# A change to a kernel

A Trainium2 kernel in Tile. Each change is traced through the code before it is run; then its result is given, and at the end why.

## The inputs

From the reference program:

~~~python
D_MODEL = 1024
BATCH = 1
SEQ = 512
DEPTH = 1
HEAD_DIM = 64
Q_BLOCK = 128
A_HEADS = 4
A_PATTERNS = ((128, 1), (512, 4), (2048, 16))
A_GROUPS = 3
A_WIDTH = A_HEADS * HEAD_DIM
B_HEADS = 4
B_WIDTH = B_HEADS * HEAD_DIM
IDX_HEADS = 4
IDX_DIM = 64
TOPK_MAX = 256
C_HEADS = 4
C_WIDTH = C_HEADS * HEAD_DIM
C_LORA_W = 32
C_LORA_A = 32
C_LORA_G = 64
C_LORA_V = 16
C_IN = 3 * C_WIDTH + C_LORA_W + C_LORA_A + C_LORA_G
C_GN_EPS = 64e-5
D_HEADS = 4
D_INNER = D_HEADS * HEAD_DIM
D_GROUPS = 2
D_STATE = 64
D_CONV = 4
D_CHUNK = 128
D_XBC = D_INNER + 2 * D_GROUPS * D_STATE
D_NORM_EPS = 1e-5
N_BRANCH = 4
BRANCH_WIDTH = 256
N_EXPERT_GROUPS = 4
EXPERTS_PER_GROUP = 8
N_EXPERTS = N_EXPERT_GROUPS * EXPERTS_PER_GROUP
TOP_K_EXPERTS = 2
D_EXPERT = 512
MOE_BLOCK = 128
LN_EPS = 1e-5
DEEPNORM_ALPHA = (2 * DEPTH) ** 0.25
DEEPNORM_BETA = (8 * DEPTH) ** -0.25
IN_WIDTH = sum(size for _, size in IN_SEGMENTS)
_first_inputs = first_inputs
_narrow_inputs = first_inputs
def setup_inputs(seed=0):
    out = dict(first_inputs(seed))
    for name, value in second_inputs(seed + 1).items():
        if name != "x":
            out[name + "_2"] = value
    return out
def setup_inputs(seed=0):
    import zlib
    import numpy as np
    out = dict(_drawn_inputs(seed))
    spreads = {}
    factors = {'ctx_2': 8.0,
     'c_ctx_2': 5.579,
     'b_ada_2': 8.0,
     'g_attn_2': 8.0,
     'w_in_2': 3.884,
     'g_qa_2': 8.0,
     'w_uq_2': 8.0,
     'g_kva_2': 8.0,
     'w_ukv_2': 6.491,
     'g_mla_q_2': 8.0,
     'g_mla_k_2': 8.0,
     'g_na_q_2': 8.0,
     'g_na_k_2': 8.0,
     'rpb_2': 8.0,
     'w_mla_o_2': 6.539,
     'w_na_o_2': 4.628,
     'w_out_2': 3.965,
     'g_mlp_2': 6.758}
    for name, (base, spread) in spreads.items():
        noise = np.random.default_rng([zlib.crc32(name.encode()), seed]).standard_normal(out[name].shape)
        drawn = base * np.exp(spread * noise) if base else spread * noise
        out[name] = jnp.asarray(drawn.astype(out[name].dtype))
    for name, factor in factors.items():
        out[name] = (out[name] * factor).astype(out[name].dtype)
    return out
~~~

## The kernel

This version passes the check below. Parts that the changes do not touch are left out, as marked.

~~~python
import math
from contextlib import ExitStack
import numpy as np
import concourse.bass as bass
import concourse.tile as tile
from concourse import mybir
F32 = mybir.dt.float32
F32R = mybir.dt.float32r
I32 = mybir.dt.int32
U32 = mybir.dt.uint32
AF = mybir.ActivationFunctionType
OP = mybir.AluOpType
AX = mybir.AxisListType
D = 1024
T = 512
# ... lines 16 to 19 left out
def ap_of(t, offset, dims):
    return bass.AP(tensor=t.tensor, offset=t.offset + offset, ap=[list(d) for d in dims])
def make_consts():
# ... lines 23 to 47 left out
    t = np.arange(T)
    c["reset"] = np.broadcast_to((t % 64 != 0).astype(np.float32), (P, T)).copy()
# ... lines 50 to 76 left out
def pack_pv(I):
    col = lambda v: np.asarray(v).reshape(-1, 128).T
# ... lines 79 to 87 left out
def pack_pv2(I):
    out = []
    for l in range(2):
        col = lambda n: np.asarray(I[n])[l].reshape(-1, 128).T
# ... lines 92 to 96 left out
def pack_rope_gains(I):
    out = []
    for l in range(2):
        row = []
        for n in ("g_mla_q_2", "g_mla_k_2"):
            g = np.asarray(I[n])[l][64:96]
            row += [g, g[_SWAP]]
        out.append(np.concatenate(row))
# ... lines 105 to 121 left out
def rope_tables():
    f = (np.float32(10000.0) ** (-np.arange(8, dtype=np.float32) / np.float32(8))).astype(np.float32)
    p = np.arange(T).reshape(4, 128)
    ar = (p % 8).astype(np.float32)[:, :, None] * f
    ac = (p // 8).astype(np.float32)[:, :, None] * f
    C = np.concatenate([np.cos(ar), np.cos(ar), np.cos(ac), np.cos(ac)], 2)
# ... lines 128 to 133 stand in the diff
        nc = self.nc
        self.uid = 0
# ... lines 136 to 144 left out
        self.pp = es.enter_context(self.tc.tile_pool(name=self.nm("ps"), bufs=1, space=bass.MemoryType.PSUM))
    def nm(self, s):
        self.uid += 1
        return f"{s}_{self.uid}"
    def ps(self, tag="mm", shape=(128, 512)):
        b = self.ps_bufs[tag]
        return self.pp.tile(list(shape), F32, name=self.nm("p" + tag), tag=tag, bufs=b)
    def mm(self, out, lhsT, rhs, start, stop):
        self.nc.tensor.matmul(out, lhsT, rhs, start=start, stop=stop)
    def load_w(self, src2d, n0, n, kc=None, k0=0):
        if kc is None:
            kc = src2d.shape[0] // 128
        raw = self.wp.tile([128, kc, n], F32, name=self.nm("wr"), tag="wr", bufs=self.wr_bufs)
        self.nc.sync.dma_start(raw, src2d[k0:k0 + kc * 128, n0:n0 + n].rearrange("(c p) n -> p c n", p=128))
        return raw
    def split_w(self, raw, eng="sv"):
        kc, n = raw.shape[1], raw.shape[2]
        hi = self.wp.tile([128, kc, n], F32R, name=self.nm("wh"), tag="wh", bufs=self.wh_bufs)
        lo = self.wp.tile([128, kc, n], F32R, name=self.nm("wl"), tag="wl", bufs=self.wh_bufs)
# ... lines 164 to 169 left out
    def weights(self, src2d, n0, n, kc=None, k0=0):
        return self.split_w(self.load_w(src2d, n0, n, kc, k0))
# ... lines 172 to 178 left out
    def form_b(self, out, w, c0, m, x, kcs, tok):
        n = len(kcs)
        for i, k in enumerate(kcs):
            self.mm3(out, (w[0][:, i, c0:c0 + m], w[1][:, i, c0:c0 + m]),
                     (x[0][:, k, tok], x[1][:, k, tok]), i == 0, i == n - 1)
    def form_a(self, out, x, kcs, tok, w, c0, m):
        n = len(kcs)
        for i, k in enumerate(kcs):
# ... lines 187 to 191 left out
    def t512(self, dt=F32, shape=(128, 512)):
        return self.tpool.tile(list(shape), dt, name=self.nm("t"), tag="t512", bufs=self.t_bufs)
    def t1024(self, shape=(128, 1024), dt=F32):
        return self.tpool.tile(list(shape), dt, name=self.nm("t"), tag="t1024", bufs=self.t2_bufs)
    def small(self, shape, dt=F32, bufs=6):
        w = int(np.prod(shape[1:]))
        tag = "s8" if w <= 8 else "s32" if w <= 32 else "s128"
        return self.tpool.tile(list(shape), dt, name=self.nm("s"), tag=tag, bufs={"s8": 24, "s32": 12, "s128": 6}[tag])
    def block1_load(self, bp):
        nc, A = self.nc, self.A
# ... lines 202 to 204 left out
        w = sum(n for _, n in _PV)
# ... lines 206 to 211 left out
    def block1_xt(self, bp):
        nc, A = self.nc, self.A
        xh = bp.tile([128, 8, T], F32R, name="xth")
        xl = bp.tile([128, 8, T], F32R, name="xtl")
        xn = [self.t1024() for _ in range(4)]
# ... lines 217 to 224 left out
        self.win = A["w_in"][0]
    def proj_b(self, w, c0, m=128):
        p = self.ps()
        self.form_b(p[:m], w, c0, m, self.x, range(8), slice(0, T))
        return p
    def branch_c(self, ob):
        nc, pv, b = self.nc, self.pv, self.b
        V, S = nc.vector, nc.scalar
        lw = self.bp.tile([128, 256], F32, name="lora_w")
        nc.sync.dma_start(lw[0:32], self.A["c_w2"][0])
        nc.sync.dma_start(lw[32:64], self.A["c_a2"][0])
        nc.sync.dma_start(lw[64:128], self.A["c_g2"][0])
        def mixed(w, c0, j):
            p = self.proj_b(w, c0)
            raw = self.t512()
            S.copy(raw, p)
            d = self.t512()
            V.tensor_sub(d[:, 1:], raw[:, :T - 1], raw[:, 1:])
            V.tensor_scalar(d[:, 0:1], raw[:, 0:1], -1.0, None, op0=OP.mult)
            o = self.t512()
            V.scalar_tensor_tensor(o, d, pv["mu"][:, j:j + 1], raw, op0=OP.mult, op1=OP.add)
            return o
# ... lines 247 to 252 stand in the diff
        S.activation(act[64:128], lor[64:128], AF.Sigmoid)
        rkv = [[None] * 3 for _ in range(2)]
        for s in range(3):
# ... lines 256 to 263 stand in the diff
        cs = slice(128 * p, 128 * p + 128)
        col = lambda n: pv[n][:, p:p + 1]
        t512 = self.t512
        ch = lambda t: t.rearrange("p (c l) -> p c l", l=64)
        pu = self.ps("at")
        self.mm(pu, lw[0:32, cs], act[0:32], True, True)
        sg = t512()
        S.activation(sg, pu, AF.Sigmoid, bias=col("w0"))
        pa = self.ps("at")
        self.mm(pa, lw[32:64, cs], act[32:64], True, True)
        a = t512()
        S.activation(a, pa, AF.Sigmoid, bias=col("a0"))
        cum = t512()
        V.tensor_tensor_scan(cum, b["reset"], sg, 0.0, op0=OP.mult, op1=OP.add)
        W = t512()
        S.activation(W, cum, AF.Exp, scale=-EM05)
        Wi = t512()
        S.activation(Wi, cum, AF.Exp, scale=EM05)
        V.tensor_sub(sg, cum, sg)
        Wp = t512()
        S.activation(Wp, sg, AF.Exp, scale=-EM05)
        wr = t512()
# ... lines 286 to 291 stand in the diff
        S.activation(sq, kkr, AF.Square)
        pn = self.ps("at")
# ... lines 294 to 302 left out
        V.scalar_tensor_tensor(km, km, 1.0, k, op0=OP.add, op1=OP.mult)
# ... lines 304 to 308 left out
        Bh, Kh, BW, KW = t512(), t512(), t512(), t512()
        V.tensor_mul(Bh, bb, Wi)
# ... lines 311 to 316 stand in the diff
        self.mm(pb, b["blk1"], rkk, True, True)
        bonus = t512()
        V.tensor_mul(bonus, pb, v)
        units = [(h, c) for c in range(8) for h in range(2)]
        hs = lambda h: slice(64 * h, 64 * h + 64)
# ... lines 322 to 343 left out
        def prod(lhsT, rhs):
            p_ = p864()
# ... lines 346 to 352 stand in the diff
        GT, RB = GB[:, :, 0:64], GB[:, :, 64:128]
        T1, TT = t864(), t864()
        V.tensor_tensor(T1, pg, u8(b["lev1n"]), op=OP.mult)
        V.tensor_tensor(T1, T1, u8(b["id64"]), op=OP.add)
# ... lines 357 to 365 stand in the diff
                T2 = t864()
                V.tensor_add(T2, T1, E)
                T1 = T2
# ... lines 369 to 374 stand in the diff
            p_ = self.ps("at").rearrange("p (c x) -> p c x", x=128)
            for c in range(4 * half, 4 * half + 4):
                for h in range(2):
# ... lines 378 to 383 stand in the diff
        V.tensor_tensor(PT, u8(b["id64"]), ch(W)[:, :, 63:64].to_broadcast([128, 8, 64]), op=OP.mult)
        V.tensor_tensor(PT, PT, prod(M1, BWn), op=OP.add)
# ... lines 386 to 388 left out
            self.mm(ph[hs(h), c], KWn[hs(h), c], Vn[hs(h), c], False, True)
        H = t864()
# ... lines 391 to 396 stand in the diff
            sn = self.small([128, 64])
            V.tensor_add(sn, pc, H[:, c])
            St.append(sn)
        py = p864()
        for h, c in units:
            if c:
# ... lines 403 to 408 stand in the diff
        self.mm(pm, b["blk1"], Y, True, True)
        V.scalar_tensor_tensor(Y, pm, -1.0 / 64, Y, op0=OP.mult, op1=OP.add)
# ... lines 411 to 415 left out
        S.activation(rs, pvr, AF.Sqrt, scale=1.0 / 64, bias=self.eps[64e-5])
# ... lines 417 to 421 left out
        self.mm(pg2, lw[64:128, cs], act[64:128], True, True)
        V.tensor_tensor(Y, Y, pg2, op=OP.mult)
        ob(p, Y)
    def branch_d(self, ob):
        nc, pv, b = self.nc, self.pv, self.b
        V, S = nc.vector, nc.scalar
        t512 = self.t512
        sel = b["sel"].rearrange("p (a x) -> p a x", x=128)
        selh = b["selh"].rearrange("p (a x) -> p a x", x=128)
        w = self.weights(self.win, 5060, 4)
        pd = self.ps()
        self.form_b(pd[0:4], w, 0, 4, self.x, range(8), slice(0, T))
        dt = t512()
        u, e, q = t512(), t512(), t512()
        R = slice(0, 4)
        V.tensor_scalar(u[R], pd[R], pv["dtb"][R], None, op0=OP.add)
        V.tensor_scalar(e[R], u[R], -1.0, None, op0=OP.mult)
        V.tensor_tensor(e[R], u[R], e[R], op=OP.min)
        S.activation(e[R], e[R], AF.Exp)
        V.tensor_scalar(q[R], e[R], 1.0, None, op0=OP.add)
        S.activation(dt[R], q[R], AF.Ln)
        V.tensor_scalar(q[R], q[R], 1.0, None, op0=OP.subtract)
        z = t512()
        V.tensor_scalar(z[R], q[R], 0.0, None, op0=OP.is_equal)
# ... lines 446 to 450 left out
        V.scalar_tensor_tensor(dt[R], u[R], 0.0, q[R], op0=OP.max, op1=OP.add)
# ... lines 452 to 454 left out
        cs = t512()
        V.tensor_scalar(u[R], dt[R], al[R], None, op0=OP.mult)
# ... lines 457 to 462 stand in the diff
        tok = self.small([128, 4, 3, 4])
        pt = self.ps("tr")
        for c in range(4):
            for i, src in enumerate((dt, cs, ce)):
# ... lines 467 to 470 left out
        def conv(w, c0, j):
            p = self.proj_b(w, c0)
# ... lines 473 to 476 left out
            for k in (2, 1, 0):
                s = 3 - k
                V.scalar_tensor_tensor(o[:, s:], raw[:, :T - s], pv["cw"][:, 4 * k + j:4 * k + j + 1], o[:, s:],
                                       op0=OP.mult, op1=OP.add)
            r = t512()
            S.activation(r, o, AF.Silu)
            return r
# ... lines 484 to 490 stand in the diff
            p = self.proj_b(w, 128 * g)
            z_ = t512()
# ... lines 493 to 503 left out
        for g in range(2):
            xd, xe = t512(), t512()
            p = nat(xT[g])
            V.tensor_tensor(hv(xd), hv(p), tok[:, :, 0, 2 * g:2 * g + 2][:, :, :, None].to_broadcast([128, 4, 2, 64]), op=OP.mult)
# ... lines 508 to 513 stand in the diff
            G = slice(64 * g, 64 * g + 64)
            for c in range(4):
                k = slice(128 * c, 128 * c + 128)
# ... lines 517 to 521 left out
        for h in range(4):
            p = self.ps("at")
            self.mm(p, selh[R, h], cs[R], True, True)
            d = t512()
            v3 = lambda t: t.rearrange("p (c l) -> p c l", c=4)
            V.tensor_tensor(v3(d), v3(p), tok[:, :, 1, h:h + 1].to_broadcast([128, 4, 128]), op=OP.subtract)
            V.tensor_scalar(d, d, 0.0, None, op0=OP.min)
            V.tensor_tensor(v3(d), v3(d), b["triu"][:, None, :].to_broadcast([128, 4, 128]), op=OP.add)
# ... lines 530 to 535 stand in the diff
            self.mm(p, sel[R, a], cs[R], True, True)
            e_ = t512()
            S.activation(e_, p, AF.Exp)
# ... lines 539 to 543 left out
        for c in range(3):
            k = slice(128 * c, 128 * c + 128)
            p = self.ps("tr", (128, 128))
            for g in range(2):
                G = slice(64 * g, 64 * g + 64)
# ... lines 549 to 552 left out
            else:
                for a in range(2):
                    V.scalar_tensor_tensor(n[:, 64 * a:64 * a + 64], st[-1][:, 64 * a:64 * a + 64],
                                           Ed[a][:, 128 * c + 127:128 * c + 128], p[:, 64 * a:64 * a + 64],
# ... lines 557 to 562 stand in the diff
                k = slice(128 * c, 128 * c + 128)
                for a in range(2):
                    o_ = slice(64 * a, 64 * a + 64)
# ... lines 566 to 580 left out
            ob(g, y)
# ... lines 582 to 589 left out
    def attend(self, P, heads, nk, vals, out, q):
        kt = nk // 128
        per = 4 // kt
        for i0 in range(0, len(heads), per):
            hh = heads[i0:i0 + per]
            pt = self.ps("tr")
            for i, h in enumerate(hh):
# ... lines 597 to 602 left out
            for i, h in enumerate(hh):
# ... lines 604 to 607 left out
    def branch_a(self, ob):
        nc, b = self.nc, self.b
        V, S = nc.vector, nc.scalar
        sel = b["sel"].rearrange("p (a x) -> p a x", x=128)
        O, NM, L = [], [], []
        R = slice(0, 4)
        for g in range(3):
            qk = []
            for s in range(2):
                w = self.weights(self.win, 768 * s + 256 * g, 256)
                ts = []
                for p in range(2):
                    ps = self.proj_b(w, 128 * p)
                    t = self.t512()
                    if g == 0:
                        S.copy(t, ps)
                    else:
# ... lines 625 to 630 stand in the diff
            Vn = self.values_a(w, tiles)
# ... lines 632 to 637 stand in the diff
                sb = self.t1024((128, 4, 256))[:, :, :nk]
                q = slice(128 * n, 128 * n + 128)
                for par in range(2):
                    hs = slice(64 * par, 64 * par + 64)
# ... lines 642 to 665 left out
        V.tensor_tensor(lo[R], NM[0][R], NM[1][R], op=OP.min)
        V.tensor_tensor(lo[R], lo[R], NM[2][R], op=OP.min)
# ... lines 668 to 677 left out
        for p in range(2):
# ... lines 679 to 684 left out
            ob(p, O[0][p])
    def branch_b(self, ob):
        nc, b = self.nc, self.b
        V, S = nc.vector, nc.scalar
        iq = []
        w = self.weights(self.win, 3072, 256)
        for p in range(2):
# ... lines 692 to 697 stand in the diff
        nc.sync.dma_start(raw[:, :, 64:132], src)
        w = self.split_w(raw)
        ik = self.t512()
        S.copy(ik, self.proj_b(w, 0))
        iw = self.small([128, 4, 4])
        pw = self.ps("tr").rearrange("p (a x) -> p a x", a=4)
        for n in range(4):
            self.form_a(pw[:, n, 0:4], self.x, range(8), slice(128 * n, 128 * n + 128), w, 128, 4)
        V.tensor_copy(iw, pw[:, :, 0:4])
        qk = []
        for s in range(2):
            w = self.weights(self.win, 2304 + 256 * s, 256)
            ts = []
            for p in range(2):
                t = self.t512()
# ... lines 713 to 723 stand in the diff
            bias = self.t512()
            if n == 0:
                V.tensor_copy(bias[:, 0:128], b["tril"])
            else:
                sc = self.t512()
                for h in range(4):
                    hs = slice(64 * (h % 2), 64 * (h % 2) + 64)
# ... lines 731 to 738 left out
                V.tensor_add(sc[:, diag], sc[:, diag], b["tril"])
                m8 = self.small([128, 8])
# ... lines 741 to 746 stand in the diff
            for h in range(4):
                hs = slice(64 * (h % 2), 64 * (h % 2) + 64)
# ... lines 749 to 763 left out
        for p in range(2):
            ob(p, out[p])
    def row_bcast(self, pool, src, n, name):
# ... lines 767 to 791 stand in the diff
        for i in range(2):
            V.bn_stats(st[:, i], x[:, 512 * i:512 * i + 512])
# ... lines 794 to 799 left out
        V.tensor_scalar(out, x, rs, nm, op0=OP.mult, op1=OP.add)
        V.tensor_mul(out, out, g)
        V.tensor_add(out, out, b)
    def out_ln1(self, mh, ml, x1d, x1):
        nc, A = self.nc, self.A
        V = nc.vector
        xs = [self.t1024() for _ in range(4)]
        for t in range(4):
            nc.sync.dma_start(xs[t], A["x"][0, t * 128:(t + 1) * 128, :])
        for jj in range(4):
            w = self.weights(A["w_out"][0], 256 * jj, 256)
            for t in range(0, 4, 2):
                p = self.ps().rearrange("p (a x) -> p a x", a=2)
                for i in range(2):
                    self.form_a(p[:, i], (mh, ml), range(8), slice(128 * (t + i), 128 * (t + i) + 128), w, 0, 256)
                    cs = slice(256 * jj, 256 * jj + 256)
                    V.scalar_tensor_tensor(xs[t + i][:, cs], xs[t + i][:, cs], ALPHA, p[:, i], op0=OP.mult, op1=OP.add)
        g = self.t1024()
        nc.sync.dma_start(g, ap_of(A["ln1_g"], 0, [[0, 128], [1, D]]))
        b = self.t1024()
        nc.sync.dma_start(b, ap_of(A["ln1_b"], 0, [[0, 128], [1, D]]))
# ... lines 821 to 823 left out
    def routing(self, rp, x1, rt):
        nc, A = self.nc, self.A
        V, S = nc.vector, nc.scalar
        tl = lambda shape, name, dt=F32: rp.tile(list(shape), dt, name=name)
# ... lines 828 to 832 left out
        nc.sync.dma_start(br[:, 0:4], ap_of(A["r_group_b"], 0, [[0, 128], [1, 4]]))
        nc.sync.dma_start(br[:, 4:36], ap_of(A["r_expert_b"], 0, [[0, 128], [1, 32]]))
# ... lines 835 to 881 left out
        V.tensor_tensor(r4, r4, den.to_broadcast([128, 4, 2]), op=OP.mult)
        ek = tl([128, 4, 2], "ek")
        V.scalar_tensor_tensor(ek, gi[:, :, 0:1].to_broadcast([128, 4, 2]), 8.0, ei[:, :, 0:2], op0=OP.mult, op1=OP.add)
        oh = tl([128, 2, 4, 32], "oh")
        for k in range(2):
            V.tensor_tensor(oh[:, k], iota[:, None, 0:32].to_broadcast([128, 4, 32]),
                            ek[:, :, k:k + 1].to_broadcast([128, 4, 32]), op=OP.is_equal)
        oa = tl([128, 4, 32], "oa")
        V.tensor_add(oa, oh[:, 0], oh[:, 1])
# ... lines 891 to 900 left out
        for k in range(2):
            V.tensor_tensor(w[:, k], pf[:, :, 0:32], oh[:, k], op=OP.mult)
# ... lines 903 to 906 left out
        V.tensor_scalar(nov, cnt, 64.0, None, op0=OP.is_gt)
        V.tensor_scalar(dv, pos, 64.0, None, op0=OP.is_ge)
# ... lines 909 to 914 left out
        for k in range(2):
            V.tensor_tensor(w[:, k], ovs[:, None, :].to_broadcast([128, 4, 32]), oh[:, k], op=OP.mult)
# ... lines 917 to 919 left out
        V.tensor_scalar(isov, dv, 1.0, None, op0=OP.min)
        V.scalar_tensor_tensor(so, so, 31.0, dv, op0=OP.add, op1=OP.add)
        V.tensor_sub(so, so, ek)
        V.tensor_tensor(so, so, isov, op=OP.mult)
# ... lines 924 to 931 left out
        V.tensor_scalar(ge, dd, 0.0, None, op0=OP.is_ge)
        V.scalar_tensor_tensor(oc, dd, 1.0, ge, op0=OP.is_le, op1=OP.mult)
        V.tensor_tensor(dd, dd, oc, op=OP.mult)
        par, s128 = tl([128, 4, 2], "par"), tl([128, 4, 2], "s128")
        V.tensor_reduce(par, dd, axis=AX.X, op=OP.add)
        V.scalar_tensor_tensor(s128, par, 64.0, pm, op0=OP.mult, op1=OP.add)
# ... lines 938 to 976 left out
        V.tensor_tensor(b1, bc(ovs), bi, op=OP.is_le)
        V.tensor_tensor(b2, bc(ov), bi, op=OP.is_gt)
# ... lines 979 to 985 left out
    def experts(self, mp, idx, io, ie, x1d, yd):
        nc, A, tc = self.nc, self.A, self.tc
        V, S = nc.vector, nc.scalar
# ... lines 989 to 995 left out
        def ffn(xg, es_, rows, to):
# ... lines 997 to 1004 left out
            for name in ("e_gate", "e_up"):
                p = self.ps()
                for h in range(2):
                    w = [wtile(name, e, h) for e in es_]
                    for k in range(4):
                        for i in range(n):
                            o = slice(64 * i, 64 * i + 64)
                            self.mm(p[o], xt[:, 4 * h + k, o], w[i][:, k], h == 0 and k == 0, h == 1 and k == 3)
                pgu.append(p)
            s = mp.tile([128, 512], F32, name=self.nm("sg"), tag="s2", bufs=4)
# ... lines 1015 to 1021 left out
            py = [self.ps("at") for _ in range(2)]
            for h in range(2):
                w = [wtile("e_down", e, h) for e in es_]
                for f in range(2):
                    for half in range(2):
                        for i in range(n):
                            o = slice(64 * i, 64 * i + 64)
                            self.mm(py[half][o], ht[:, 2 * h + f, o], w[i][:, f, 512 * half:512 * half + 512],
                                    h == 0 and f == 0, h == 1 and f == 1)
            y = mp.tile([128, D], F32, name=self.nm("y"), tag="x4", bufs=6)
            for half in range(2):
                V.tensor_copy(y[:rows, 512 * half:512 * half + 512], py[half][:rows])
            nc.gpsimd.indirect_dma_start(out=yd, out_offset=bass.IndirectOffsetOnAxis(ap=to, axis=0),
                                         in_=y[:rows], in_offset=None, bounds_check=2 * T - 1, oob_is_err=False)
        for i in range(16):
            xg = mp.tile([128, D], F32, name=self.nm("xg"), tag="x4", bufs=6)
# ... lines 1038 to 1040 left out
            yield
        tab, eid = tc.dram_tile([64, 2, 16], I32, name="ovtab"), tc.dram_tile([1, 16], I32, name="oveid")
# ... lines 1043 to 1045 left out
        with tc.For_i(0, nb, 1) as b:
# ... lines 1047 to 1051 left out
            xg = mp.tile([64, D], F32, name=self.nm("xg"), tag="x4", bufs=6)
# ... lines 1053 to 1055 left out
    def combine(self, mp, rt, x1d, yd, x2):
        nc, A = self.nc, self.A
        V = nc.vector
        tl = lambda w, dt=F32: mp.tile([128, w], dt, name=self.nm("cb"), tag="x4" if w == D else f"cb{w}", bufs=6 if w == D else 4)
        g, b = tl(D), tl(D)
        nc.sync.dma_start(g, ap_of(A["ln2_g"], 0, [[0, 128], [1, D]]))
        nc.sync.dma_start(b, ap_of(A["ln2_b"], 0, [[0, 128], [1, D]]))
        for m in range(4):
# ... lines 1064 to 1069 left out
            for k in range(2):
                y = tl(D)
# ... lines 1072 to 1074 left out
    def block2_load(self, gp):
        nc, A = self.nc, self.A
        w = sum(n for _, n in _PV2)
# ... lines 1078 to 1087 left out
        self.gtd = self.tc.dram_tile([2, 2, 2, D], F32, name="gtd")
# ... lines 1089 to 1091 left out
    def ada(self, l):
        nc, A = self.nc, self.A
        V, S = nc.vector, nc.scalar
        wa = A["w_ada_2"][l]
        cv = self.cvec.rearrange("p (k v) -> p k v", v=2)
        for part in (1, 0, 2, 4, 3, 5):
            p = self.ps()
            for h in range(4):
                w = self.load_w(wa, D * part, D, kc=2, k0=256 * h)
                for i in range(2):
# ... lines 1102 to 1114 stand in the diff
                    self.tp(pt[:, 2 * k:2 * k + 2], row[0:2, 128 * k:128 * k + 128])
                j = 2 * (part // 3) + (1 - part % 3)
                dst = self.modc[:, l, :, j].rearrange("p v k -> p k v")
                src = pt[:, 0:16].rearrange("p (k v) -> p k v", v=2)
                if part % 3 == 1:
                    g = self.pv2[l]["ga" if part < 3 else "gm"]
                    V.scalar_tensor_tensor(dst, src, 1.0, g[:, :, None].to_broadcast([128, 8, 2]), op0=OP.add, op1=OP.mult)
                else:
                    V.tensor_copy(dst, src)
            yield
# ... lines 1125 to 1129 left out
    def norm_mod(self, xs, a, sh):
        V, S = self.nc.vector, self.nc.scalar
        nt = len(xs)
        xn = []
        for x in xs:
            y, ss = self.t1024(), self.small([128, 1])
            S.activation(y, x, AF.Square, accum_out=ss)
            r = self.rstd([128, 1], ss, D)
# ... lines 1138 to 1153 left out
    def fb(self, w, c0, x, nt, kcs=range(8), m=128):
        p = self.ps()
        n = len(kcs)
        for i, k in enumerate(kcs):
# ... lines 1158 to 1160 left out
    def fa(self, out, x, t, w, c0, m, kcs=range(8)):
        n = len(kcs)
        s = slice(128 * t, 128 * t + 128)
        for i, k in enumerate(kcs):
            X = (x[0][k // 2][:, k % 2, s], x[1][k // 2][:, k % 2, s])
            self.mm3(out, X, (w[0][:, i, c0:c0 + m], w[1][:, i, c0:c0 + m]), i == 0, i == n - 1)
    def lora(self, l, col, nch, gain, h, nt):
        V, S = self.nc.vector, self.nc.scalar
        N = 128 * nt
        hi, lo, sq = [], [], []
        for jj in range(nch // 2):
            w = self.weights(self.w2in[l], col + 256 * jj, 256)
            hi.append(self.t1024((128, 2, N), F32R))
            lo.append(self.t1024((128, 2, N), F32R))
            for i in range(2):
                p = self.fb(w, 128 * i, h, nt)
                g = gain[:, 2 * jj + i:2 * jj + i + 1]
# ... lines 1178 to 1197 left out
    def mla_qkv(self, l, h, nt, ctx, want_q):
        nc, A, V, S = self.nc, self.A, self.nc.vector, self.nc.scalar
        pv = self.pv2[l]
        rg = self.small([128, 4, 32])
        nc.sync.dma_start(rg, ap_of(A["ropeg"][l], 0, [[0, 128], [1, 128]]))
        hv = lambda t: t[:, 0:768].rearrange("p (h x) -> p h x", h=8)
        sw = lambda ap: ap.rearrange("p h (a s x) -> p h a s x", a=2, s=2)
        def rope_tab(t, k):
            if ctx:
                return None
            cg, sg = self.small([128, 1, 32]), self.small([128, 1, 32])
            V.tensor_tensor(cg[:, 0], self.rope[:, t, 0], rg[:, 2 * k], op=OP.mult)
            V.tensor_tensor(sg[:, 0], self.rope[:, t, 1], rg[:, 2 * k + 1], op=OP.mult)
            return cg, sg
        def rope(dst, src, tab, k, n):
# ... lines 1213 to 1215 left out
            cg, sg = tab
            a, b = self.t512()[:, 0:32 * n].rearrange("p (h x) -> p h x", h=n), self.t512()[:, 0:32 * n].rearrange("p (h x) -> p h x", h=n)
            V.tensor_tensor(a, src, cg.to_broadcast([128, n, 32]), op=OP.mult)
            for i in range(2):
                V.tensor_tensor(sw(b)[:, :, :, i], sw(src)[:, :, :, 1 - i],
                                sw(sg)[:, :, :, i].to_broadcast([128, n, 2, 8]), op=OP.mult)
            V.tensor_add(dst, a, b)
        Q = None
        if want_q:
            cq, rq = self.lora(l, 2048, 6, pv["gqa"], h, nt)
            mq = [self.t1024() for _ in range(nt)]
            for jj in range(3):
                w = self.weights(A["w_uq_2"][l], 256 * jj, 256)
                for t in range(nt):
                    p = self.ps()
                    self.fa(p[:, 0:256], cq, t, w, 0, 256, range(6))
                    S.activation(mq[t][:, 256 * jj:256 * jj + 256], p[:, 0:256], AF.Copy, scale=rq[:, t:t + 1])
            Q = [self.t1024((96, 2, 128 * nt)) for _ in range(4)]
# ... lines 1234 to 1244 left out
        wr = self.weights(self.w2in[l], 3072, 32)
# ... lines 1246 to 1252 left out
        w = self.split_w(self.load_w(A["w_ukv_2"][l], 0, D))
        K = [self.t1024((96, 1024 // (128 * nt), 128 * nt)) for _ in range(8 * 128 * nt // 1024)]
        Vt = [self.t512() for _ in range(nt)]
# ... lines 1256 to 1279 left out
    def na_qkv(self, l, h, nt, want_q):
        A, V, S = self.A, self.nc.vector, self.nc.scalar
        pv = self.pv2[l]
        N = 128 * nt
        out = []
        for s, g in ((0, "nq"), (1, "nk")):
# ... lines 1286 to 1288 left out
            tiles = [self.t1024((128, 2, N)) for _ in range(2)]
            for jj in range(2):
                w = self.weights(self.w2in[l], 3104 + 512 * s + 256 * jj, 256)
                for t in range(nt):
# ... lines 1293 to 1301 left out
                    self.heads_t(lambda i: xn[:, 128 * i:128 * i + 128], pv[g],
                                 lambda i: tiles[jj][:, :, 128 * t:128 * t + 128], 0, 2, 2)
            out.append(tiles)
        Vt = [self.t512() for _ in range(nt)]
        for jj in range(2):
            w = self.weights(self.w2in[l], 3104 + 1024 + 256 * jj, 256)
            for t in range(nt):
                p = self.ps()[:, 0:256]
                self.fa(p, h, t, w, 0, 256)
                S.copy(Vt[t][:, 256 * jj:256 * jj + 256], p)
# ... lines 1312 to 1331 left out
        V, S = self.nc.vector, self.nc.scalar
        l = self.small([128, 1])
        V.tensor_scalar(m, m, -scale, None, op0=OP.mult)
        S.activation(P, src, AF.Exp, scale=scale, bias=m, accum_out=l)
        V.reciprocal(l, l)
        V.tensor_scalar(P, P, l, None, op0=OP.mult)
    def mla_attention(self, Q, keys, vals, nt):
        V, S = self.nc.vector, self.nc.scalar
        nk = sum(n for _, n in keys)
        y = [self.t1024((128, 2, 128 * nt)) for _ in range(2)]
        for pr in range(4):
            for t in range(nt):
                Ps = []
                for h in (2 * pr, 2 * pr + 1):
                    p = self.ps("s", (128, 1024))
                    o = 0
                    for tiles, n in keys:
                        per = 1024 // n
                        k0 = 0
                        while k0 < n:
# ... lines 1352 to 1364 left out
    def na_attention(self, l, Q, K, Vt, Vs, Kc, Vc):
        nc, A, V, S = self.nc, self.A, self.nc.vector, self.nc.scalar
        y = [self.t1024((128, 2, T)) for _ in range(2)]
        for pr in range(4):
# ... lines 1369 to 1373 left out
            for t in range(4):
                Ps = []
                w0 = _WSTART[t]
                for i in range(2):
                    hs = slice(64 * i, 64 * i + 64)
# ... lines 1379 to 1393 left out
    def na_dense(self, Q, K, Vt, nt):
        V, S = self.nc.vector, self.nc.scalar
        nk = 128 * nt
        y = [self.t1024((128, 2, nk)) for _ in range(2)]
        for pr in range(4):
            for t in range(nt):
                Ps = []
                for i in range(2):
                    hs = slice(64 * i, 64 * i + 64)
# ... lines 1403 to 1419 left out
    def gate_rows(self, l, which, v):
        g = self.t1024()
        self.nc.sync.dma_start(g, ap_of(self.gtd[l, which, v], 0, [[0, 128], [1, D]]))
        return g
    def merge2(self, l, h, ys, xs, v):
        A, V, S = self.A, self.nc.vector, self.nc.scalar
        nt = len(xs)
        N = 128 * nt
# ... lines 1428 to 1430 left out
        for jj in range(4):
            mh.append(self.t1024((128, 2, N), F32R))
            ml.append(self.t1024((128, 2, N), F32R))
            acc = [None, None]
            for b in range(2):
                wg = self.weights(self.w2in[l], D * b + 256 * jj, 256)
                wy = self.weights(wo[b], 256 * jj, 256)
                for i in range(2):
                    sg = self.t512()[:, 0:N]
                    S.activation(sg, self.fb(wg, 128 * i, h, nt), AF.Sigmoid)
                    p = self.fb(wy, 128 * i, Y[b], nt, range(4))
                    V.tensor_tensor(sg, sg, p, op=OP.mult)
                    if b == 0:
                        acc[i] = sg
                    else:
                        V.tensor_add(sg, sg, acc[i])
                        self.split(mh[-1][:, i], ml[-1][:, i], sg)
        gt = self.gate_rows(l, 0, v)
        for jj in range(4):
            w = self.weights(A["w_out_2"][l], 256 * jj, 256)
            cs = slice(256 * jj, 256 * jj + 256)
            for t in range(nt):
# ... lines 1453 to 1455 left out
                V.tensor_tensor(u, p, gt[:, cs], op=OP.mult)
                V.tensor_add(xs[t][:, cs], xs[t][:, cs], u)
    def mlp(self, l, h, xs, v):
        A, V, S = self.A, self.nc.vector, self.nc.scalar
        nt = len(xs)
        N = 128 * nt
        acc = [self.t1024() for _ in range(nt)]
        for kb in range(4):
            hh, hl = [], []
            for jj in range(4):
                w = self.weights(A["w_ff1_2"][l], D * kb + 256 * jj, 256)
# ... lines 1467 to 1474 left out
            for jj in range(4):
                w = self.weights(A["w_ff2_2"][l], 256 * jj, 256, kc=8, k0=D * kb)
                cs = slice(256 * jj, 256 * jj + 256)
                for t in range(nt):
                    p = self.ps()[:, 0:256]
                    self.fa(p, (hh, hl), t, w, 0, 256)
                    if kb == 0:
                        S.copy(acc[t][:, cs], p)
                    else:
                        V.tensor_tensor(acc[t][:, cs], acc[t][:, cs], p, op=OP.add)
        gt = self.gate_rows(l, 1, v)
        for t in range(nt):
            V.tensor_mul(acc[t], acc[t], gt)
            V.tensor_add(xs[t], xs[t], acc[t])
    def context(self, kvd):
        nc, A = self.nc, self.A
        xs = [self.t1024() for _ in range(2)]
# ... lines 1492 to 1541 left out
    def kv_dram(self):
        out = []
        for l in range(2):
            d = {}
            for k, p, w in (("K", 96, 1024), ("V", 128, 512), ("NK", 128, 512), ("NV", 128, 512)):
                d[k] = [self.tc.dram_tile([p, w], F32, name=f"kv{k}{l}{i}") for i in range(2)]
            out.append(d)
        return out
def build(tc, A, out):
    nc = tc.nc
    with ExitStack() as es:
        k = Kernel(tc, A, es)
        gp = es.enter_context(tc.tile_pool(name="gp", bufs=1))
        k.block2_load(gp)
        k.w2in = A["w_in_2"]
        x1d = tc.dram_tile([T, D], F32, name="x1d")
# ... lines 1558 to 1567 stand in the diff
            with tc.tile_pool(name="xp1", bufs=1) as xp:
                k.block1_load(k.bp)
# ... lines 1570 to 1582 stand in the diff
                for j in range(8):
                    k.split(mh[:, j], ml[:, j], acc[j])
                x1 = [k.t1024() for _ in range(4)]
                k.out_ln1(mh, ml, x1d, x1)
        with ExitStack() as ph:
# ... lines 1588 to 1592 left out
            x1 = [rp.tile([128, D], F32, name=f"x1_{t}") for t in range(4)]
# ... lines 1594 to 1596 left out
            for _ in k.experts(mp, idx, io, ie, x1d, yd):
                pass
            x2 = [mp.tile([128, D], F32, name=f"x2_{t}") for t in range(4)]
# ... lines 1600 to 1602 left out
        with ExitStack() as ph:
            k.psum(ph, mm=2, tr=2, s=2)
            rp = ph.enter_context(tc.tile_pool(name="rope", bufs=1))
            k.rope = rp.tile([128, 4, 2, 32], F32, name="rope")
            nc.sync.dma_start(k.rope, A["rope"])
# ... lines 1608 to 1616 stand in the diff
                nc.sync.dma_start(xs[t], x2d[128 * t:128 * t + 128, :])
            for l in range(2):
# ... lines 1619 to 1622 left out
_DIRECT = ["x", "w_in", "c_w2", "c_a2", "c_g2", "w_branch", "w_out", "ln1_g", "ln1_b", "r_group", "r_group_b", "r_expert",
           "r_expert_b", "e_gate", "e_up", "e_down", "ln2_g", "ln2_b", "ctx_2", "w_ada_2", "b_ada_2", "w_in_2", "w_uq_2",
# ... lines 1625 to 1627 left out
def kernel(**inputs):
    import concourse.bacc as _bacc
    from concourse.bass_utils import run_bass_kernel_spmd as _run
    nc = _bacc.Bacc("TRN2", target_bir_lowering=False, num_devices=1)
    data = {n: np.asarray(inputs[n]) for n in _DIRECT}
# ... lines 1633 to 1639 left out
    out = nc.dram_tensor("out_0_dram", (1, T, D), F32, kind="ExternalOutput").ap()
# ... lines 1641 to 1644 left out
~~~

## The check

Each version is built for the chip and then run in the instruction-level simulator with its race detector on. The run must end, and the outputs must be finite and agree with the reference within bounds. A version can fail by a data race, a semaphore race, a deadlock, NaN or inf, wrong values, a read of memory that it has not written, or a refusal by the build. The simulator fills memory that was never written with NaN and refuses most reads of bytes that still belong to an earlier tile. Tile gives a tile its slot at its first write; tiles of one tag take their slots in the order in which the code first writes them, while other ready work may be reordered; a deadlock over slots is found when the kernel is built.

## Change 1, to the kernel above

~~~diff
--- before.py
+++ after.py
@@ -128,6 +128,27 @@
     S = np.concatenate([-np.sin(ar), np.sin(ar), -np.sin(ac), np.sin(ac)], 2)
     return np.ascontiguousarray(np.stack([C, S], 2).transpose(1, 0, 2, 3).astype(np.float32))
 ROPE = rope_tables()
+def run(g):
+    try:
+        while True:
+            next(g)
+    except StopIteration as e:
+        return e.value
+def weave(main, fill, k):
+    owed = 0.0
+    while True:
+        try:
+            next(main)
+        except StopIteration as e:
+            return e.value
+        owed += k
+        while owed >= 1:
+            owed -= 1
+            next(fill, None)
+        yield
+def chain(*gens):
+    for g in gens:
+        yield from g
 class Kernel:
     def __init__(self, tc, A, es):
         self.tc, self.nc, self.A, self.es = tc, tc.nc, A, es
@@ -247,6 +268,7 @@
         base = 3396
         w = self.weights(self.win, base + 768, 128)
         lor = mixed(w, 0, 6)
+        yield
         act = self.t512()
         S.activation(act[0:32], lor[0:32], AF.Tanh)
         V.tensor_copy(act[32:64], lor[32:64])
@@ -256,8 +278,8 @@
             w = self.weights(self.win, base + 256 * s, 256)
             for p in range(2):
                 rkv[p][s] = mixed(w, 128 * p, 2 * s + p)
-        for p in range(2):
-            self.branch_c_pair(p, *rkv[p], act, lw, ob)
+            yield
+        yield from weave(self.branch_c_pair(0, *rkv[0], act, lw, ob), self.branch_c_pair(1, *rkv[1], act, lw, ob), 1)
     def branch_c_pair(self, p, r, k, v, act, lw, ob):
         nc, pv, b = self.nc, self.pv, self.b
         V, S = nc.vector, nc.scalar
@@ -286,6 +308,7 @@
         V.tensor_sub(ch(wr), ch(cum)[:, :, 63:64].to_broadcast([128, 8, 64]), ch(cum))
         Wr = t512()
         S.activation(Wr, wr, AF.Exp, scale=-EM05)
+        yield
         kkr = t512()
         V.tensor_scalar(kkr, k, col("kk"), None, op0=OP.mult)
         sq = t512()
@@ -311,6 +334,7 @@
         V.tensor_mul(Kh, km, Wi)
         V.tensor_mul(BW, bb, Wr)
         V.tensor_mul(KW, km, Wr)
+        yield
         rkk = t512()
         V.scalar_tensor_tensor(rkk, r, col("rk"), km, op0=OP.mult, op1=OP.mult)
         pb = self.ps("at")
@@ -346,7 +370,9 @@
             for h, c in units:
                 self.mm(p_[hs(h), c], lhsT[hs(h), c], rhs[hs(h), c], True, True)
             return p_
+        yield
         GB, AK = ab(Bh), ab(Kh)
+        yield
         pg = prod(AR[:, 0], ch(Bh))
         u8 = lambda ap: ap[:, None, :].to_broadcast([128, 8, 64])
         lev = b["lev"].rearrange("p (a x) -> p a x", x=64)
@@ -357,9 +383,11 @@
         V.tensor_tensor(TT, GT, u8(lev[:, 0]), op=OP.mult)
         V.tensor_tensor(TT, TT, u8(b["id64"]), op=OP.add)
         for l in range(1, 6):
+            yield
             NT, P1 = t864(), t864()
             V.tensor_tensor(NT, GT, u8(lev[:, l]), op=OP.mult)
             S.copy(P1, prod(NT, T1))
+            yield
             ET = prod(P1, TT)
             if l < 5:
                 E = prod(TT, P1)
@@ -369,6 +397,7 @@
             TT2 = t864()
             V.tensor_add(TT2, TT, ET)
             TT = TT2
+        yield
         S.copy(X[:, :, 1, :], prod(AK[:, :, 0:64], Vn))
         M = self.t1024((128, 8, 128))
         for half in range(2):
@@ -378,6 +407,7 @@
                     self.mm(p_[hs(h), c - 4 * half], TT[hs(h), c], X[hs(h), c].rearrange("p a x -> p (a x)"), True, True)
             S.copy(M[:, 4 * half:4 * half + 4], p_)
         M1, M2 = M[:, :, 0:64], M[:, :, 64:128]
+        yield
         Q = t864()
         V.tensor_tensor(Q, prod(M1, RB), AR[:, 1], op=OP.add)
         PT = t864()
@@ -391,6 +421,7 @@
         S.copy(H, ph)
         St = [None, H[:, 0]]
         for c in range(1, 7):
+            yield
             pc = self.ps("tr", (128, 64))
             for h in range(2):
                 self.mm(pc[hs(h)], PT[hs(h), c], St[c][hs(h)], True, True)
@@ -403,6 +434,7 @@
                 self.mm(py[hs(h), c], St[c][hs(h)], Q[hs(h), c], True, False)
             self.mm(py[hs(h), c], M2[hs(h), c], RB[hs(h), c], c == 0, False)
             self.mm(py[hs(h), c], Vn[hs(h), c], AK[hs(h), c, 64:128], False, True)
+        yield
         Y = t512()
         S.copy(ch(Y), py)
         pm = self.ps("at")
@@ -457,6 +489,7 @@
         for c in range(4):
             k = slice(128 * c, 128 * c + 128)
             V.tensor_tensor_scan(cs[R, k], self.c["ones"][R], u[R, k], 0.0, op0=OP.mult, op1=OP.add)
+        yield
         ce = t512()
         c4 = lambda t: t[R].rearrange("p (c l) -> p c l", l=128)
         V.tensor_sub(c4(ce), c4(cs)[:, :, 127:128].to_broadcast([4, 4, 128]), c4(cs))
@@ -484,7 +517,9 @@
         w1 = self.weights(self.win, 4548, 256)
         w2 = self.weights(self.win, 4804, 256)
         xT = [conv(w1, 0, 0), conv(w1, 128, 1)]
+        yield
         bT, cT = conv(w2, 0, 2), conv(w2, 128, 3)
+        yield
         w = self.weights(self.win, 4292, 256)
         zs = []
         for g in range(2):
@@ -508,6 +543,7 @@
             V.tensor_tensor(hv(xe), hv(xd), dte[:, :, 2 * g:2 * g + 2][:, :, :, None].to_broadcast([128, 4, 2, 64]), op=OP.mult)
             Xd.append(xd)
             Xe.append(xe)
+        yield
         SC = []
         for g in range(2):
             p = self.ps("at")
@@ -530,6 +566,7 @@
             S.activation(d, d, AF.Exp)
             V.tensor_mul(d, d, SC[h // 2])
             MT.append(d)
+            yield
         Ct, Ed = [], []
         for a in range(2):
             p = self.ps("at")
@@ -557,6 +594,7 @@
                                            op0=OP.mult, op1=OP.add)
             st.append(n)
         for g in range(2):
+            yield
             G = slice(64 * g, 64 * g + 64)
             p, po = self.ps("at"), self.ps("at")
             for c in range(4):
@@ -625,6 +663,7 @@
                         S.copy(t.rearrange("p (r i) -> p i r", r=4), ps.rearrange("p (i r) -> p i r", r=4))
                     ts.append(t)
                 qk.append(ts)
+                yield
             qT, kT = qk
             w = self.weights(self.win, 1536 + 256 * g, 256)
             tiles = [slice(128 * i, 128 * i + 128) if g == 0 else slice(i, T, 4) for i in range(4)]
@@ -632,6 +671,7 @@
             og = [self.t512() for _ in range(2)]
             nm, l = self.t512(), self.t512()
             for n in range(4):
+                yield
                 k0 = max(0, n - 1) if g == 0 else n
                 nk = 128 * (n + 1 - k0)
                 mask = (b["tril"] if nk == 128 else b["band"]) if g == 0 else b["tril"] if g == 1 else b["res4"]
@@ -692,6 +732,7 @@
             t = self.t512()
             S.copy(t, self.proj_b(w, 128 * p))
             iq.append(t)
+        yield
         raw = self.wp.tile([128, 8, 132], F32, name=self.nm("wr"), tag="wr", bufs=self.wr_bufs)
         src = self.win[:, 3328:3396].rearrange("(c p) n -> p c n", p=128)
         nc.sync.dma_start(raw[:, :, 0:64], src[:, :, 0:64])
@@ -713,11 +754,13 @@
                 S.copy(t, self.proj_b(w, 128 * p))
                 ts.append(t)
             qk.append(ts)
+            yield
         qT, kT = qk
         w = self.weights(self.win, 2816, 256)
         Vn = self.values_a(w, [slice(128 * i, 128 * i + 128) for i in range(4)])
         out = [self.t512() for _ in range(2)]
         for n in range(4):
+            yield
             q = slice(128 * n, 128 * n + 128)
             nk = 128 * (n + 1)
             diag = slice(nk - 128, nk)
@@ -741,6 +784,8 @@
                 for i in range(16):
                     V.max(m8, sc[:, :nk])
                     V.match_replace(sc[:, :nk], m8, sc[:, :nk], MARK)
+                    if i % 4 == 3:
+                        yield
                 V.tensor_scalar(bias[:, :nk], sc[:, :nk], MARK, NEG, op0=OP.not_equal, op1=OP.mult)
             P = []
             ls, mx = self.small([128, 4]), self.small([128, 4])
@@ -767,25 +812,31 @@
         t = pool.tile([128, n], F32, name=name)
         self.nc.sync.dma_start(t, ap_of(src, 0, [[0, 128], [1, n]]))
         return t
-    def merge(self, o, n, acc, first):
+    def gates(self, n, gd):
+        for jj in range(4):
+            wg = self.weights(self.win, 5064 + D * n + 256 * jj, 256)
+            for h in range(2):
+                sg = self.t512()
+                self.nc.scalar.activation(sg, self.proj_b(wg, 128 * h), AF.Sigmoid)
+                self.nc.scalar.dma_start(gd[2 * jj + h], sg)
+                yield
+    def merge(self, o, n, gd, acc, first):
         nc = self.nc
-        V, S = nc.vector, nc.scalar
+        V = nc.vector
         oh, ol = self.t1024((128, 2, T), F32R), self.t1024((128, 2, T), F32R)
         self.split(oh, ol, o)
         wb = self.split_w(self.load_w(self.A["w_branch"][0, n], 0, D))
-        for jj in range(4):
-            wg = self.weights(self.win, 5064 + D * n + 256 * jj, 256)
-            for h in range(2):
-                j = 2 * jj + h
-                sg = self.t512()
-                S.activation(sg, self.proj_b(wg, 128 * h), AF.Sigmoid)
-                p = self.ps()
-                self.form_b(p, wb, 128 * j, 128, (oh, ol), range(2), slice(0, T))
-                if first:
-                    V.tensor_tensor(acc[j], sg, p, op=OP.mult)
-                else:
-                    V.tensor_tensor(sg, sg, p, op=OP.mult)
-                    V.tensor_add(acc[j], acc[j], sg)
+        for j in range(8):
+            sg = self.t512()
+            nc.sync.dma_start(sg, gd[j])
+            p = self.ps()
+            self.form_b(p, wb, 128 * j, 128, (oh, ol), range(2), slice(0, T))
+            if first:
+                V.tensor_tensor(acc[j], sg, p, op=OP.mult)
+            else:
+                V.tensor_tensor(sg, sg, p, op=OP.mult)
+                V.tensor_add(acc[j], acc[j], sg)
+        yield
     def layer_norm(self, x, g, b, out):
         V, S = self.nc.vector, self.nc.scalar
         st = self.small([128, 2, 6])
@@ -1102,13 +1153,15 @@
                     for q in range(4):
                         self.mm(p[32 * q:32 * q + 2, 0:256], cv[:, 2 * h + i], w[:, i, 256 * q:256 * q + 256],
                                 h == 0 and i == 0, h == 3 and i == 1)
-            row, ba = self.t1024(), self.t1024()
-            nc.sync.dma_start(ba[0:2], ap_of(A["b_ada_2"][l], D * part, [[0, 2], [1, D]]))
+                if h < 3:
+                    yield
+            row = self.t1024()
+            nc.sync.dma_start(row[0:2], ap_of(A["b_ada_2"][l], D * part, [[0, 2], [1, D]]))
             for q in range(4):
                 cs = slice(256 * q, 256 * q + 256)
-                V.tensor_tensor(row[0:2, cs], p[32 * q:32 * q + 2, 0:256], ba[0:2, cs], op=OP.add)
+                V.tensor_tensor(row[0:2, cs], row[0:2, cs], p[32 * q:32 * q + 2, 0:256], op=OP.add)
             if part in (2, 5):
-                nc.sync.dma_start(self.gtd[l, part // 3], row[0:2])
+                nc.gpsimd.dma_start(self.gtd[l, part // 3], row[0:2])
             else:
                 pt = self.ps("tr")
                 for k in range(8):
@@ -1558,10 +1611,11 @@
         x2d = tc.dram_tile([T, D], F32, name="x2d")
         yd = tc.dram_tile([2 * T, D], F32, name="yd")
         rt = tc.dram_tile([T, 2], F32, name="rt")
+        gd = [[tc.dram_tile([128, T], F32, name=f"gd{n}_{j}") for j in range(8)] for n in range(4)]
         kvd = k.kv_dram()
         with ExitStack() as ph:
             k.psum(ph, mm=3, tr=2, at=3)
-            k.wr_bufs, k.wh_bufs, k.t_bufs, k.t2_bufs = 3, 2, 24, 10
+            k.wr_bufs, k.wh_bufs, k.t_bufs, k.t2_bufs = 3, 2, 28, 11
             k.wp = ph.enter_context(tc.tile_pool(name="wp1", bufs=1))
             k.tpool = ph.enter_context(tc.tile_pool(name="tp1", bufs=1))
             k.bp = ph.enter_context(tc.tile_pool(name="bp1", bufs=1))
@@ -1570,13 +1624,14 @@
                 k.block1_xt(xp)
                 o = [k.t1024((128, 2, T)) for _ in range(4)]
                 ob = lambda n: lambda p, y: nc.vector.tensor_copy(o[n][:, p], y)
-                k.branch_c(ob(2))
-                k.branch_d(ob(3))
-                k.branch_b(ob(1))
-                k.branch_a(ob(0))
+                fill = chain(k.gates(2, gd[2]), k.gates(3, gd[3]), k.gates(1, gd[1]), k.gates(0, gd[0]), k.ada(0), k.ada(1))
                 acc = [k.t512() for _ in range(8)]
-                for i, n in enumerate((2, 3, 1, 0)):
-                    k.merge(o[n], n, acc, i == 0)
+                run(weave(k.branch_c(ob(2)), fill, 1.3))
+                run(weave(chain(k.branch_d(ob(3)), k.merge(o[2], 2, gd[2], acc, True), k.branch_b(ob(1)),
+                                k.merge(o[3], 3, gd[3], acc, False), k.branch_a(ob(0))), fill, 0.6))
+                run(fill)
+                run(k.merge(o[1], 1, gd[1], acc, False))
+                run(k.merge(o[0], 0, gd[0], acc, False))
             with tc.tile_pool(name="mp1", bufs=1) as mp:
                 mh = mp.tile([128, 8, T], F32R, name="mh")
                 ml = mp.tile([128, 8, T], F32R, name="ml")
@@ -1608,9 +1663,6 @@
             k.wr_bufs, k.wh_bufs, k.t_bufs, k.t2_bufs = 3, 2, 13, 28
             k.wp = ph.enter_context(tc.tile_pool(name="wp2", bufs=1))
             k.tpool = ph.enter_context(tc.tile_pool(name="tp2", bufs=1))
-            for l in range(2):
-                for _ in k.ada(l):
-                    pass
             k.context(kvd)
             xs = [k.t1024() for _ in range(4)]
             for t in range(4):
~~~

### Trace

1. The diff, in order.
 - New `run`, `weave` and `chain` drive generators.
 - `branch_c` gains yields (one after `lor`, one per `s`) and ends in `yield from weave(pair 0, pair 1, 1)` in place of a loop over p.
 - `branch_c_pair` gains yields only; it uses tags t512, t1024, "at" and "tr".
 - `branch_d`, `branch_a` and `branch_b` gain yields.
 - `merge` loses its gate part. `gates` stores sigmoids to DRAM tiles `gd` through `nc.scalar.dma_start`, and `merge` loads them through sync.
 - `ada` yields between weight chunks, drops `ba`, adds in place in `row`, and stores `gtd` from gpsimd.
 - `build` adds `gd`, sets t_bufs 24→28 and t2_bufs 10→11, and reorders the phase. The later `ada` loop is removed.

2. Is every generator driven to its end? `run` loops `next(g)` until StopIteration, so its argument is exhausted. `chain` uses `yield from`, so each member is exhausted too. `weave` differs: on `next(main)` raising StopIteration it executes `return e.value`, and nothing after that touches `fill`. A fill is therefore completed only if it ends before main does, or if someone drains it afterwards. For the outer weaves, `run(fill)` drains the gates and ada. For the inner weave in `branch_c`, the fill is an anonymous `self.branch_c_pair(1, ...)` with no other reference.

3. The yields in one `branch_c_pair` all come from the diff, since the function was called as a plain function before. They are:
 - after `Wr`: 1;
 - before `rkk`: 2;
 - before `GB, AK`: 3, and after it: 4;
 - loop `for l in range(1, 6)`, two each: 14;
 - before `S.copy(X...)`: 15;
 - before `Q`: 16;
 - loop `for c in range(1, 7)`, one each: 22;
 - before `Y = t512()`: 23.
 Both pairs have 23, since p alters no loop bound in the printed code.

4. The inner weave by hand, k = 1.
 - Trip 1: main reaches yield 1, owed becomes 1, fill reaches yield 1, owed 0, weave yields.
 - Trip 12: both stand at yield 12.
 - Trip 23: main reaches yield 23, fill reaches yield 23.
 - Trip 24: `next(main)` runs pair 0's tail (`Y`, the norm, `pg2`, `ob(0, Y)`) and raises StopIteration; `weave` returns at once.
 Pair 1 stands at its 23rd yield. It would need a 24th `next` for `S.copy(ch(Y), py)`, the group norm and `ob(p, Y)`. No line gives it one, and `branch_c` ends there.

5. What is lost? `ob(2)` is `nc.vector.tensor_copy(o[n][:, p], y)`. Only p = 0 was emitted, so `o[2][:, 0]` is written and `o[2][:, 1]` is not. The tile has shape (128, 2, T), 4 KiB per partition; the second 2 KiB gets no writer. Does another line write it? `ob(3)`, `ob(1)` and `ob(0)` go to other tiles, and `merge` only reads `o`. So no.

6. Who reads it? `k.merge(o[2], 2, gd[2], acc, True)` runs in the chain after `branch_d`, and does `self.split(oh, ol, o)` over the whole of `o`. That takes in `o[2][:, 1]`. The slot belongs to tag t1024, used earlier by tiles such as `xn`, so those bytes are either never written or left from an earlier tile of the slot. Both are refused in the simulator. Afterwards `form_b(..., range(2), ...)` would contract k = 1 into every acc tile.

7. Could the build stop first over slots? In t1024, the two pairs hold visible `M` and likely AR, X, GB and AK each, about 10, plus `o[2]` for 11, against t2_bufs = 11. Some of those allocations are in lines left out. In t512, on entry `act` and six `rkv` tiles are live; after the first yields each pair holds a, W, Wi, Wp and Wr, which gives 17, and pair 1's later section peaks at an estimated 26 or so, against 28. `acc` gets its slots only at first write, in `merge`. Several lines are left out, so the total is not certain, but no printed line shows an overflow.

8. Does the fill add t1024 during branch C? Its yields number 1 + 3 + 23 = 27, and at 1.3 that makes 35 fill steps. The gates use 4 × 8 = 32, and the other 3 are the first ada chunks, before `row` is allocated. So no t1024 comes from the fill there. It also means every `gd` tile is stored in program order before any `merge` reads it. Tile tracks the DRAM tile's write and read; the Trainium skill says that a shared DMA queue gives no order and a completion semaphore does, and Tile emits those semaphores.

9. PSUM under the interleave. `ada` keeps one "mm" bank across yields; mm = 3 leaves two for `proj_b` and `merge`, each using one at a time. The two `py` tiles span the last yield; if `p864` uses "at" (its line is left out), two of three are held and the third serves other products. Pair 1's `py` has no reader, so it can be released after its matmuls. No hang appears from this.

10. The `ada` edits. `row` is loaded by DMA before the in-place add, which has one PSUM input, and the skill allows VectorE at most one such tensor input. The gpsimd DMA moves SBUF to DRAM with no PSUM, so it is legal. `cvec`, `pv2` and `gtd` come from `block2_load`, called before phase 1. That closes on the call order in `build`.

11. Weighing. The one certain fault is the abandoned tail of pair 1: half of `o[2]` has no writer on any schedule and is read in the first `merge`. A slot deadlock at build time is only possible, and depends on unseen lines. The forecast is a read of bytes that were never written or still belong to an earlier tile.

Verdict before the run: it reads memory that it has not written, or goes out of bounds (chance of passing: 3 in 100).

### Result

The version read memory that it had not written, or went out of bounds.

~~~text
RuntimeError: Attempt to read data for sbuf tensor t_16_211 (id: 20) accessed memory that's potentially conflicting with
  - t_5_148 (line 216, 
~~~

## Trying a fix

Steps 4 to 6 found this. The tensor read, `t_16_211` (id 20), is likely `o[2]`; `t_5_148`, the cut message's conflicting tensor (line 216), is likely an `xn` tile whose bytes the unwritten half still holds. Pair 1 must be kept by name and drained.

~~~diff
--- before.py
+++ after.py
@@ -280,5 +280,7 @@
                 rkv[p][s] = mixed(w, 128 * p, 2 * s + p)
             yield
-        yield from weave(self.branch_c_pair(0, *rkv[0], act, lw, ob), self.branch_c_pair(1, *rkv[1], act, lw, ob), 1)
+        pairs = [self.branch_c_pair(p, *rkv[p], act, lw, ob) for p in range(2)]
+        yield from weave(pairs[0], pairs[1], 1)
+        yield from pairs[1]
     def branch_c_pair(self, p, r, k, v, act, lw, ob):
         nc, pv, b = self.nc, self.pv, self.b
~~~

Pair 1 resumes at its 23rd yield and emits its tail with `ob(1, Y)`, so both halves of `o[2]` are written before `merge`. No yield is added, so the 35 fill steps stay. Its `py` now lives through pair 0's tail: with likely two of three "at" banks held, one rotates. The build already placed both pairs' earlier tiles, which makes a deadlock unlikely; wrong values hidden behind the stopped read remain the main risk. Chance of passing: 87 in 100.

The patched version passed the check.

The run bears out the cause: with the kept `pairs[1]` drained, the check passes; it was not run on a chip. The patch cures the fault and gives up nothing; the outer weaves already have `run(fill)`. The forecast's "two of three "at" banks held, one rotates" rests on `p864`'s left-out line. Even so, `pm` needs `Y`, whose copy is pair 0's last read of `py`, so two can rotate from there.

## Why change 1 failed

A generator emits only the code that `next` reaches, and `weave` in this change stops asking its filler once main ends. With equal yield counts and one step each, everything after the filler's last yield is lost. Before the change the plain loop called `branch_c_pair` to its end for each p, which wrote both halves of `o[2]`.

A chip would be harmed too (not run): half of branch C's output is never computed, and stale bytes enter every `acc` tile.

The trace in hindsight. The forecast was right and so was its cause. Steps 2 to 6 decided it and hold. Recounted: 1 + 1 + 2 + 10 + 1 + 1 + 6 + 1 = 23 yields a pair; 1 + 3 + 23 = 27 outer yields; 27 × 1.3 = 35.1, so 35 fill steps, 32 of them gates. Step 1's tag list for `branch_c_pair` is incomplete: `sn = self.small([128, 64])` takes tag "s128", six tiles a pair against 6 slots, and step 7 did not count that tag for two interleaved pairs.

Step 7's "about 10" and "an estimated 26 or so" rested on left-out lines, as did step 9's tag for `p864`. The patched version keeps the same buffer counts and runs pair 1 to its end, which settles the open doubt about a slot deadlock, "s128" included; the failing version also got past the build, where such a deadlock is found.

To carry over. When straight calls become interleaved generators, count the yields of each and check who drains the filler once the main one stops: a driver that returns on the main's end drops whatever the filler has not reached, and with equal yield counts and one step each that is the code after its last yield.
